# A change to a kernel

A Trainium2 kernel in Tile for eight cores. Each change is traced through the code before it is run; then its result is given, and at the end why.

## The reference

~~~python
import math
import jax, jax.numpy as jnp
from jax import lax
import numpy as np
D_MODEL = 1024
BATCH = 1
SEQ = 256
DEPTH = 2
D_RNN = D_MODEL
RG_HEADS = 4
RG_BLOCK = D_RNN // RG_HEADS
RG_CONV_WIDTH = 4
RG_C = 8.0
D_CONV = D_MODEL
CONV_KERNEL = 31
D_FF = D_MODEL * 7 // 2
N_EXPERTS = 8
TOP_K = 2
D_FF_EXPERT = D_MODEL * 7 // 2
RMS_EPS = 1e-6
LN_EPS = 1e-5
kernel_name = "hybrid_rglru_conformer_moe_trunk"
def rms_norm(x, g):
    x32 = x.astype(jnp.float32)
    y = x32 * lax.rsqrt(jnp.mean(x32 * x32, axis=-1, keepdims=True) + RMS_EPS)
    return (y * g.astype(jnp.float32)).astype(x.dtype)
def layer_norm(x, g, b):
    x32 = x.astype(jnp.float32)
    mu = jnp.mean(x32, axis=-1, keepdims=True)
    xc = x32 - mu
    var = jnp.mean(xc * xc, axis=-1, keepdims=True)
    y = xc * lax.rsqrt(var + LN_EPS) * g.astype(jnp.float32) + b.astype(jnp.float32)
    return y.astype(x.dtype)
def causal_depthwise_conv(x, w, b):
    width, chans = w.shape
    y = lax.conv_general_dilated(
        x, w[:, None, :].astype(x.dtype), window_strides=(1,), padding=[(width - 1, 0)],
        dimension_numbers=("NWC", "WIO", "NWC"), feature_group_count=chans)
    return y + b
def rg_lru(x, gate_a_w, gate_a_b, gate_x_w, gate_x_b, lam):
    bsz, seq, ch = x.shape
    xh = x.reshape(bsz, seq, RG_HEADS, RG_BLOCK)
    r = jax.nn.sigmoid((jnp.einsum("bshi,hij->bshj", xh, gate_a_w) + gate_a_b).astype(jnp.float32))
    i = jax.nn.sigmoid((jnp.einsum("bshi,hij->bshj", xh, gate_x_w) + gate_x_b).astype(jnp.float32))
    r = r.reshape(bsz, seq, ch)
    i = i.reshape(bsz, seq, ch)
    log_a = -RG_C * r * jax.nn.softplus(-lam.astype(jnp.float32))
    a = jnp.exp(log_a)
    mult = jnp.sqrt(-jnp.expm1(2.0 * log_a))
    u = mult * (i * x.astype(jnp.float32))
    def combine(left, right):
        a1, b1 = left
        a2, b2 = right
        return a1 * a2, a2 * b1 + b2
    _, h = lax.associative_scan(combine, (a, u), axis=1)
    return h.astype(x.dtype)
def recurrent_block(h, w_in, conv_w, conv_b, ga_w, ga_b, gx_w, gx_b, lam, w_out):
    proj = jnp.einsum("bsd,dn->bsn", h, w_in)
    y_branch, x_branch = jnp.split(proj, 2, axis=-1)
    y_branch = jax.nn.gelu(y_branch, approximate=True)
    x_branch = causal_depthwise_conv(x_branch, conv_w, conv_b)
    x_branch = rg_lru(x_branch, ga_w, ga_b, gx_w, gx_b, lam)
    return jnp.einsum("bsn,nd->bsd", y_branch * x_branch, w_out)
def conformer_conv_module(h, w_pw1, b_pw1, dw_w, dw_b, ln_g, ln_b, w_pw2, b_pw2):
    u = jnp.einsum("bsd,dn->bsn", h, w_pw1) + b_pw1
    val, gate = jnp.split(u, 2, axis=-1)
    u = val * jax.nn.sigmoid(gate)
    u = causal_depthwise_conv(u, dw_w, dw_b)
    u = layer_norm(u, ln_g, ln_b)
    u = jax.nn.silu(u)
    return jnp.einsum("bsn,nd->bsd", u, w_pw2) + b_pw2
def swiglu(h, w_gate_up, w_down):
    gu = h @ w_gate_up
    g, up = jnp.split(gu, 2, axis=-1)
    return (jax.nn.silu(g) * up) @ w_down
def moe_swiglu(h, router, w_gate_up, w_down):
    bsz, seq, d = h.shape
    hf = h.reshape(bsz * seq, d)
    logits = (hf @ router).astype(jnp.float32)
    vals, idx = lax.top_k(logits, TOP_K)
    weights = jax.nn.softmax(vals, axis=-1)
    gates = jnp.sum(jax.nn.one_hot(idx, N_EXPERTS, dtype=jnp.float32) * weights[..., None], axis=1)
    gates = gates.astype(hf.dtype)
    y = jnp.zeros_like(hf)
    for e in range(N_EXPERTS):
        y = y + gates[:, e:e + 1] * swiglu(hf, w_gate_up[e], w_down[e])
    return y.reshape(bsz, seq, d)
def setup_float32(seed: int = 0) -> dict:
    key = jax.random.key(0)
    ks = jax.random.split(key, 32)
    f32 = jnp.float32
    n_even = (DEPTH + 1) // 2
    n_odd = DEPTH // 2
    def nrm(k, shape, fan_in):
        return jax.random.normal(k, shape, f32) * (fan_in ** -0.5)
    def small(k, shape, scale=0.02):
        return jax.random.normal(k, shape, f32) * scale
    u = jax.random.uniform(ks[11], (n_even, D_RNN), f32, minval=0.9, maxval=0.999)
    rec_lambda = jnp.log(u) - jnp.log1p(-u)
    return {
        "x": jax.random.normal(ks[0], (BATCH, SEQ, D_MODEL), f32),
        "norm_mix": 1.0 + small(ks[1], (DEPTH, D_MODEL)),
        "norm_ffn": 1.0 + small(ks[2], (DEPTH, D_MODEL)),
        "norm_out": 1.0 + small(ks[3], (D_MODEL,)),
        "rec_w_in": nrm(ks[4], (n_even, D_MODEL, 2 * D_RNN), D_MODEL),
        "rec_conv_w": nrm(ks[5], (n_even, RG_CONV_WIDTH, D_RNN), RG_CONV_WIDTH),
        "rec_conv_b": small(ks[6], (n_even, D_RNN)),
        "rec_gate_a_w": nrm(ks[7], (n_even, RG_HEADS, RG_BLOCK, RG_BLOCK), RG_BLOCK),
        "rec_gate_a_b": small(ks[8], (n_even, RG_HEADS, RG_BLOCK)),
        "rec_gate_x_w": nrm(ks[9], (n_even, RG_HEADS, RG_BLOCK, RG_BLOCK), RG_BLOCK),
        "rec_gate_x_b": small(ks[10], (n_even, RG_HEADS, RG_BLOCK)),
        "rec_lambda": rec_lambda,
        "rec_w_out": nrm(ks[12], (n_even, D_RNN, D_MODEL), D_RNN),
        "ffn_w_gate_up": nrm(ks[13], (n_even, D_MODEL, 2 * D_FF), D_MODEL),
        "ffn_w_down": nrm(ks[14], (n_even, D_FF, D_MODEL), D_FF),
        "cnv_w_pw1": nrm(ks[15], (n_odd, D_MODEL, 2 * D_CONV), D_MODEL),
        "cnv_b_pw1": small(ks[16], (n_odd, 2 * D_CONV)),
        "cnv_dw_w": nrm(ks[17], (n_odd, CONV_KERNEL, D_CONV), CONV_KERNEL),
        "cnv_dw_b": small(ks[18], (n_odd, D_CONV)),
        "cnv_ln_g": 1.0 + small(ks[19], (n_odd, D_CONV)),
        "cnv_ln_b": small(ks[20], (n_odd, D_CONV)),
        "cnv_w_pw2": nrm(ks[21], (n_odd, D_CONV, D_MODEL), D_CONV),
        "cnv_b_pw2": small(ks[22], (n_odd, D_MODEL)),
        "moe_router": nrm(ks[23], (n_odd, D_MODEL, N_EXPERTS), D_MODEL),
        "moe_w_gate_up": nrm(ks[24], (n_odd, N_EXPERTS, D_MODEL, 2 * D_FF_EXPERT), D_MODEL),
        "moe_w_down": nrm(ks[25], (n_odd, N_EXPERTS, D_FF_EXPERT, D_MODEL), D_FF_EXPERT),
    }
def reference_float32(x, norm_mix, norm_ffn, norm_out, rec_w_in, rec_conv_w, rec_conv_b,
              rec_gate_a_w, rec_gate_a_b, rec_gate_x_w, rec_gate_x_b, rec_lambda, rec_w_out,
              ffn_w_gate_up, ffn_w_down, cnv_w_pw1, cnv_b_pw1, cnv_dw_w, cnv_dw_b,
              cnv_ln_g, cnv_ln_b, cnv_w_pw2, cnv_b_pw2, moe_router, moe_w_gate_up, moe_w_down):
    h = x
    for layer in range(DEPTH):
        j = layer // 2
        if layer % 2 == 0:
            h = h + recurrent_block(rms_norm(h, norm_mix[layer]), rec_w_in[j], rec_conv_w[j],
                                    rec_conv_b[j], rec_gate_a_w[j], rec_gate_a_b[j],
                                    rec_gate_x_w[j], rec_gate_x_b[j], rec_lambda[j], rec_w_out[j])
            h = h + swiglu(rms_norm(h, norm_ffn[layer]), ffn_w_gate_up[j], ffn_w_down[j])
        else:
            h = h + conformer_conv_module(rms_norm(h, norm_mix[layer]), cnv_w_pw1[j], cnv_b_pw1[j],
                                          cnv_dw_w[j], cnv_dw_b[j], cnv_ln_g[j], cnv_ln_b[j],
                                          cnv_w_pw2[j], cnv_b_pw2[j])
            h = h + moe_swiglu(rms_norm(h, norm_ffn[layer]), moe_router[j], moe_w_gate_up[j],
                               moe_w_down[j])
    return rms_norm(h, norm_out)
_drawn_inputs = setup_float32
def setup_float32(seed=0):
    import zlib
    import numpy as np
    out = dict(_drawn_inputs(seed))
    spreads = {}
    factors = {'norm_out': 27.07,
     'rec_gate_a_b': 8.0,
     'rec_gate_x_b': 8.0,
     'cnv_ln_b': 2.967,
     'cnv_b_pw1': 3.46,
     'cnv_dw_b': 2.718,
     'cnv_ln_g': 2.818}
    for name, (base, spread) in spreads.items():
        noise = np.random.default_rng([zlib.crc32(name.encode()), seed]).standard_normal(out[name].shape)
        drawn = base * np.exp(spread * noise) if base else spread * noise
        out[name] = __import__('jax').numpy.asarray(drawn.astype(out[name].dtype))
    for name, factor in factors.items():
        out[name] = (out[name] * factor).astype(out[name].dtype)
    return out
def setup_inputs():
    return {k: jnp.asarray(v).astype(jnp.bfloat16) for k, v in setup_float32(0).items()}
def reference(**inputs):
    out = reference_float32(**{k: v.astype(jnp.float32) for k, v in inputs.items()})
    return jax.tree.map(lambda v: v.astype(jnp.bfloat16), out)
~~~

## The kernel

This version passes the check below.

~~~python
import concourse.bass as bass
import concourse.tile as tile
from concourse import mybir, masks
BF = mybir.dt.bfloat16
FH = mybir.dt.float16
F32 = mybir.dt.float32
U32 = mybir.dt.uint32
I32 = mybir.dt.int32
A = mybir.AluOpType
ACT = mybir.ActivationFunctionType
ET = mybir.EngineType
PSUM = bass.MemoryType.PSUM
EIGHT = ("core_a", "core_b", "hbm")
HEAD = ("core_a", "core_b")
GROUPS = [list(range(8))]
P = 128
T = 256
CAP = 128
CAPS = (64, 72, 80, 88, 96, 104, 112, 120, 128)
FE = 3584
RMS_EPS = 1e-6
LN_EPS = 1e-5
def input_shard_spec():
    return {
        "rec_gate_a_w": (None, HEAD, None, "hbm"),
        "rec_gate_x_w": (None, HEAD, None, "hbm"),
        "rec_gate_a_b": (None, HEAD, "hbm"),
        "rec_gate_x_b": (None, HEAD, "hbm"),
        "rec_conv_w": (None, None, HEAD),
        "rec_conv_b": (None, HEAD),
        "rec_lambda": (None, EIGHT),
        "rec_w_out": (None, None, EIGHT),
        "ffn_w_down": (None, EIGHT, None),
        "cnv_dw_w": (None, None, EIGHT),
        "cnv_dw_b": (None, EIGHT),
        "moe_w_gate_up": (None, EIGHT, None, None),
        "moe_w_down": (None, EIGHT, None, None),
    }
def kernel(tc, ins, outs):
    with tc.manual_schedule(engines={ET.PE, ET.DVE, ET.Activation, ET.Pool, ET.SP}):
        body(tc, ins, outs)
def body(tc, ins, outs):
    nc = tc.nc
    out = outs[0]
    V, G, S, PE, SP = nc.vector, nc.gpsimd, nc.scalar, nc.tensor, nc.sync
    def exchange(dst, src, repeat=None, rearrange=None):
        with tc.collective(replica_groups=GROUPS, shared_outs=[dst], sems=1) as cc:
            (recv,) = cc.sems
            inc = cc.remote_dma_broadcast_einops(dst, src, remote_sem=recv, repeat=repeat, rearrange=rearrange)
            cc.wait_inc(recv, inc, acquire=[dst])
    def exchange_stats(dst, src, sdst, ssrc):
        with tc.collective(replica_groups=GROUPS, shared_outs=[dst, sdst], sems=2) as cc:
            r0, r1 = cc.sems
            i0 = cc.remote_dma_broadcast_einops(dst, src, remote_sem=r0, repeat="R p f -> S p R f")
            i1 = cc.remote_dma_broadcast_einops(sdst, ssrc(), remote_sem=r1, repeat="R p f -> S p R f")
            cc.wait_inc(r0, i0, acquire=[dst])
            cc.wait_inc(r1, i1, acquire=[sdst])
    def load(out, in_, after=None):
        d = SP.dma_start(out=out, in_=in_)
        if after is not None:
            tc.add_manual_dep(d.ins, after.ins.name, mybir.DependencyInfo(mybir.DependencyClass.Sync, mybir.DependencyReason.DATA), reason="pace")
        return d
    with (
        tc.tile_pool(name="persist", bufs=1) as pool,
        tc.tile_pool(name="work", bufs=1) as work,
        tc.tile_pool(name="region", bufs=1) as region,
        tc.tile_pool(name="psum", bufs=1, space=PSUM) as psum,
    ):
        def ps(tag, dt=F32, n=512):
            return psum.tile([P, n], dt, name="ps_" + tag, tag=tag)
        def at(offset, shape, dt, name):
            return region.tile(shape, dt, name=name, tag=name, offset=offset)
        def slot(tag, shape, dt, name):
            return work.tile(shape, dt, name=name, tag=tag)
        xs = slot("slot0", [P, 2, 1024], BF, "xs")
        for k in range(2):
            load(xs[:, k, :], ins["x"][0, k * P:(k + 1) * P, :])
        pid = nc.partition_id()
        own = pid % 2
        rown = at(72704, [16, P], BF, "rown")
        rowa = at(72704 + 256, [13, P], BF, "rowa")
        S.dma_start(out=rown[:], in_=ins["norm_mix"].rearrange("l (k p) -> (l k) p", p=P))
        ident = work.tile([P, P], BF, name="ident")
        masks.make_identity(nc, ident[:])
        for i in range(2):
            S.dma_start(out=rowa[4 * i:4 * i + 4, :], in_=ins["rec_conv_w"][0][:, i * P:i * P + P])
        G.dma_start(out=rowa[8:10, :], in_=ins["rec_conv_b"][0].rearrange("(k p) -> k p", p=P))
        G.dma_start(out=rowa[10:11, :], in_=ins["rec_gate_a_b"][0])
        G.dma_start(out=rowa[11:12, :], in_=ins["rec_gate_x_b"][0])
        G.dma_start(out=rowa[12:13, :], in_=ins["rec_lambda"][:, :])
        rowb = at(72704 + 512, [68, P], BF, "rowb")
        w_in = ins["rec_w_in"][0].rearrange("(k p) n -> p k n", p=P)
        wx = at(0, [P, 8, T], BF, "wx")
        load(wx[:], w_in[:, :, bass.ds((pid // 2) * T + 1024, T)])
        wy = at(4096, [P, 8, P], BF, "wy")
        load(wy[:], w_in[:, :, bass.ds(pid * P, P)])
        gw = at(22528, [P, 2, 2, P], BF, "gw")
        for g, nm in enumerate(("rec_gate_a_w", "rec_gate_x_w")):
            load(gw[:, g], ins[nm][0, 0].rearrange("(k p) n -> p k n", p=P))
        xo = at(23552, [P, 2, P], BF, "xo")
        load(xo[:], ins["x"][0].rearrange("(k p) n -> p k n", p=P)[:, :, bass.ds(pid * P, P)])
        wout = at(20480, [P, 8, P], BF, "wout")
        load(wout[:], ins["rec_w_out"][0].rearrange("(k p) n -> p k n", p=P))
        load(rowb[0:2, :], ins["cnv_b_pw1"][0].rearrange("(h n) -> h n", h=2)[:, bass.ds(pid * P, P)])
        load(rowb[33:34, :], ins["cnv_dw_b"][:, :])
        load(rowb[66:67, :], ins["cnv_b_pw2"][:, bass.ds(pid * P, P)])
        load(rowb[67:68, :], ins["norm_ffn"][1:2, bass.ds(pid * P, P)])
        fgu = at(6144, [P, 8, 2, 448], BF, "fgu")
        fsrc = ins["ffn_w_gate_up"][0].rearrange("(k p) n -> p k n", p=P)
        for h in range(2):
            load(fgu[:, :, h, :], fsrc[:, :, bass.ds(pid * 448 + FE * h, 448)])
        rt = work.tile([P, 8], BF, name="rt")
        load(rt[:], ins["moe_router"][0, bass.ds(pid * P, P), :])
        gsrc = ins["moe_w_gate_up"][0, 0].rearrange("(k p) (h n) -> p k h n", p=P, h=2)
        dsrc = ins["moe_w_down"][0, 0].rearrange("(k p) n -> p k n", p=P)
        gu = [None] * 7
        wd = [None] * 7
        bulk = []
        for b in range(7):
            bulk += [("g", b, h, q) for q in range(4) for h in range(2)]
            if b:
                bulk += [("d", b - 1, 0, q) for q in range(4)]
        bulk += [("d", 6, 0, q) for q in range(4)]
        def load_bulk(n, after=None):
            for _ in range(n):
                kind, b, h, q = bulk.pop(0)
                if kind == "g":
                    if gu[b] is None:
                        gu[b] = pool.tile([P, 8, 2, 512], BF, name="gu%d" % b) if b < 6 else at(0, [P, 8, 2, 512], BF, "gu6")
                    load(gu[b][:, 2 * q:2 * q + 2, h, :], gsrc[:, 2 * q:2 * q + 2, h, b * 512:b * 512 + 512], after)
                else:
                    if wd[b] is None:
                        wd[b] = at((24576, 32768, 40960, 49152, 57344, 65536, 16384)[b], [P, 4, 1024], BF, "wd%d" % b)
                    load(wd[b][:, q, :], dsrc[:, 4 * b + q, :], after)
                after = None
        load_bulk(2)
        onesb = work.tile([P, P], BF, name="onesb")
        V.memset(onesb[:], 1.0)
        onesf = work.tile([P, P], F32, name="onesf")
        V.memset(onesf[:], 1.0)
        pw = ps("f")
        for _ in range(11):
            PE.matmul(pw[:, 0:P], lhsT=onesb[:], rhs=onesb[:], start=True, stop=True)
        epsc = work.tile([P, 1], F32, name="epsc")
        V.memset(epsc[:], RMS_EPS)
        mhalf = work.tile([P, 2], F32, name="mhalf")
        V.memset(mhalf[:], -0.5)
        identh = work.tile([P, P], FH, name="identh")
        V.tensor_copy(identh[:], ident[:])
        identf = work.tile([P, P], F32, name="identf")
        V.tensor_copy(identf[:], ident[:])
        ident4 = at(24064, [P, P], BF, "ident4")
        V.tensor_scalar(ident4[:], ident[:], 4.0, None, A.mult)
        upper = work.tile([P, P], BF, name="upper")
        G.affine_select(out=upper[:], in_=onesb[:], pattern=[[1, P]], compare_op=A.is_gt, fill=0.0, base=0, channel_multiplier=-1)
        iota = work.tile([P, CAP], FH, name="iota")
        G.iota(iota[:], [[1, CAP]], base=0, channel_multiplier=0, allow_small_or_imprecise_dtypes=True)
        G.dma_start(out=rowb[2:33, :], in_=ins["cnv_dw_w"][0])
        G.dma_start(out=rowb[34:50, :], in_=ins["norm_ffn"].rearrange("l (k p) -> (l k) p", p=P))
        for i, nm in enumerate(("cnv_ln_g", "cnv_ln_b")):
            G.dma_start(out=rowb[50 + 8 * i:58 + 8 * i, :], in_=ins[nm][0].rearrange("(k p) -> k p", p=P))
        limits = work.tile([1, len(CAPS)], F32, name="limits")
        for i, c in enumerate(CAPS):
            V.memset(limits[:, i:i + 1], float(c))
        invh = work.tile([P, P], FH, name="invh")
        V.memset(invh[:], 1.0 / 1024)
        invb = work.tile([P, P], BF, name="invb")
        V.memset(invb[:], 1.0 / 1024)
        fill = work.tile([P, T], BF, name="fill")
        V.memset(fill[:], 0.5)
        def warm(n, src=None, tag="f"):
            pw = ps(tag)
            src = fill[:] if src is None else src
            for _ in range(n):
                PE.matmul(pw[:, 0:T], lhsT=onesb[:] if src.dtype == BF else identh[:], rhs=src, start=True, stop=True)
        def rstd(dst, src, n, eps):
            V.tensor_scalar(dst, src, 1.0 / n, eps, A.mult, A.add)
            np_, w = dst.shape
            G.tensor_tensor(dst, dst, mhalf[:np_, :w], A.pow)
        def spread_diag(r2):
            dd = slot("dd", [P, 2, P], F32, "dd")
            for t in range(2):
                V.tensor_scalar(dd[:, t, :], identf[:], r2[:, t:t + 1], None, A.mult)
            return dd
        def spread(r2, name, o=None, dd=None):
            if dd is None:
                dd = spread_diag(r2)
            pb = ps("m")
            for t in range(2):
                PE.matmul(pb[:, t * P:t * P + P], lhsT=onesf[:], rhs=dd[:, t, :], start=True, stop=True)
            if o is None:
                return pb
            rb = at(o, [P, T], F32, "rb" + name)
            S.copy(rb[:], pb[:, 0:T])
            return (pb, rb) if name == "b" else rb
        veca = work.tile([P, 29], F32, name="veca")
        pv = ps("y0", BF, 1024)
        ss = work.tile([P, 2], F32, name="ss")
        rs = work.tile([P, 2], F32, name="rs")
        col = work.tile([P, 12], F32, name="col")
        junk = slot("slot4", [P, 2, 1024], BF, "junk")
        for t in range(2):
            S.activation(junk[:, t, :], xs[:, t, :], ACT.Square, accum_out=ss[:, t:t + 1])
        xT = slot("slot3", [P, 8, T], FH, "xT")
        pxs = [ps("g", BF, 1024), ps("u", BF, 1024)]
        for t in range(2):
            for k in range(8):
                PE.transpose(pxs[k // 4][:, (k % 4) * T + t * P:(k % 4) * T + t * P + P], xs[:, t, k * P:k * P + P], ident[:])
            if t == 0:
                PE.transpose(pv[:, 0:16], rown[:], ident[:16, :16])
                V.tensor_copy(veca[:, 13:29], pv[:, 0:16])
                for _ in range(4):
                    PE.matmul(pw[:, 0:P], lhsT=onesb[:], rhs=onesb[:], start=True, stop=True)
        pv1 = ps("y1", BF, 1024)
        def gain(k):
            src = pxs[k // 4][:, (k % 4) * T:(k % 4) * T + T]
            if k >= 4:
                S.activation(xT[:, k, :], src, ACT.Copy, scale=veca[:, 13 + k:14 + k])
            else:
                V.tensor_scalar(xT[:, k, :], src, veca[:, 13 + k:14 + k], None, A.mult)
        for k in range(8):
            gain(k)
            if k == 1:
                rstd(rs[:], ss[:], 1024, RMS_EPS)
        px0, px1, py = ps("g2"), ps("u2"), ps("f")
        for k in (0, 4, 1, 5, 2, 6, 3, 7):
            if k == 1:
                PE.transpose(pv1[:, 0:13], rowa[:], ident[:13, :13])
            PE.matmul(px0[:, 0:T], lhsT=wx[:, k, 0:P], rhs=xT[:, k, :], start=(k == 0), stop=(k == 7))
            PE.matmul(px1[:, 0:T], lhsT=wx[:, k, P:T], rhs=xT[:, k, :], start=(k == 0), stop=(k == 7))
        V.tensor_copy(veca[:, 0:13], pv1[:, 0:13])
        V.scalar_tensor_tensor(col[:, 0:1], veca[:, 12:13], -1.0, veca[:, 12:13], A.mult, A.min)
        dgr = at(38912, [P, 8, P], BF, "dgr")
        for i in range(4, 8):
            G.tensor_scalar(dgr[:, i, :], ident[:], veca[:, i:i + 1], None, A.mult)
        rb0 = spread(rs, "x")
        for k in range(8):
            PE.matmul(py[:, 0:T], lhsT=wy[:, k, :], rhs=xT[:, k, :], start=(k == 0), stop=(k == 7))
        for i in range(4):
            V.tensor_scalar(dgr[:, i, :], ident[:], veca[:, i:i + 1], None, A.mult)
        xpad = at(24576, [P, 2, T + 3], FH, "xpad")
        V.memset(xpad[:, :, 0:3], 0.0)
        px0s = at(26656, [P, T], F32, "px0s")
        V.tensor_copy(px0s[:], px0[:, 0:T])
        rbs = at(65536, [P, T], F32, "rbs")
        S.activation(col[:, 1:2], col[:, 0:1], ACT.Exp)
        S.activation(col[:, 2:3], col[:, 1:2], ACT.Ln, bias=1.0)
        S.copy(rbs[:], rb0[:, 0:T])
        S.activation(col[:, 11:12], col[:, 0:1], ACT.Exp)
        V.tensor_tensor(xpad[:, 0, 3:], px0s[:], rb0[:, 0:T], A.mult)
        V.tensor_tensor(xpad[:, 1, 3:], px1[:, 0:T], rbs[:], A.mult)
        yv = at(27680, [P, T], F32, "yv")
        V.tensor_tensor(yv[:], py[:, 0:T], rbs[:], A.mult)
        V.tensor_scalar(col[:, 3:4], veca[:, 12:13], -1.0, 0.0, A.mult, A.max)
        V.tensor_scalar(col[:, 8:10], veca[:, 10:12], 0.5, None, A.mult)
        y2 = at(28704, [P, T], F32, "y2")
        S.activation(y2[:], yv[:], ACT.Square, scale=0.044715 ** 0.5)
        pc = [ps("g"), ps("y0")]
        for h in range(2):
            for j in range(4):
                PE.matmul(pc[h][:, 0:T], lhsT=dgr[:, 4 * h + j, :], rhs=xpad[:, h, j:j + T], start=(j == 0), stop=(j == 3))
        xc = at(25632, [P, 2, T], FH, "xc")
        V.tensor_scalar(xc[:, 0, :], pc[0][:, 0:T], veca[:, 8:9], None, A.add)
        V.scalar_tensor_tensor(y2[:], y2[:], 1.0, yv[:], A.add, A.mult)
        S.activation(xc[:, 1, :], pc[1][:, 0:T], ACT.Identity, bias=veca[:, 9:10])
        pgr, pgi = ps("u"), ps("g2")
        for g, dst in ((0, pgr), (1, pgi)):
            for k in range(2):
                PE.matmul(dst[:, 0:T], lhsT=gw[:, g, k, :], rhs=xc[:, k, :], start=(k == 0), stop=(k == 1))
        V.tensor_tensor(col[:, 4:5], col[:, 2:3], col[:, 3:4], A.add)
        V.tensor_scalar(col[:, 6:7], col[:, 4:5], -8.0, None, A.mult)
        ty = at(29728, [P, T], F32, "ty")
        tr = at(30752, [P, 2, T], F32, "tr")
        S.activation(ty[:], y2[:], ACT.Tanh, scale=0.7978845608028654)
        S.activation(tr[:, 0, :], pgr[:, 0:T], ACT.Tanh, scale=0.5, bias=col[:, 8:9])
        S.activation(tr[:, 1, :], pgi[:, 0:T], ACT.Tanh, scale=0.5, bias=col[:, 9:10])
        a2 = at(33824, [P, T], F32, "a2")
        S.activation(a2[:], tr[:, 0, :], ACT.Exp, scale=col[:, 6:7], bias=col[:, 6:7])
        xcf = at(26656, [P, T], F32, "xcf")
        V.tensor_copy(xcf[:], xc[:, bass.ds(own, 1), :].rearrange("p o t -> p (o t)"))
        u = at(35872, [P, T], F32, "u")
        V.scalar_tensor_tensor(u[:], tr[:, 1, :], 1.0, xcf[:], A.add, A.mult)
        ge2 = at(37920, [P, T], F32, "ge2")
        V.scalar_tensor_tensor(ge2[:], ty[:], 1.0, yv[:], A.add, A.mult)
        mu = at(34848, [P, T], F32, "mu")
        S.activation(mu[:], a2[:], ACT.Sqrt, scale=-1.0, bias=1.0)
        av = at(32800, [P, T], F32, "av")
        S.activation(av[:], a2[:], ACT.Sqrt)
        V.tensor_tensor(u[:], u[:], mu[:], A.mult)
        hs = at(36896, [P, T], F32, "hs")
        V.tensor_tensor_scan(hs[:], av[:], u[:], 0.0, A.mult, A.add)
        yh = at(64512, [P, T], FH, "yh")
        V.tensor_tensor(yh[:], hs[:], ge2[:], A.mult)
        S.activation(col[:, 7:8], col[:, 0:1], ACT.Silu)
        yg = slot("slot2", [P, 8, T], FH, "yg")
        exchange(yg[:], yh[:], repeat="R p f -> S p R f")
        vecb = work.tile([P, 68], F32, name="vecb")
        pv2 = ps("m", BF, 1024)
        warm(36)
        PE.transpose(pv2[:, 0:68], rowb[0:68, :], ident[:68, :68])
        V.tensor_copy(vecb[:], pv2[:, 0:68])
        hg = work.tile([P, 1], F32, name="hg")
        V.tensor_scalar(hg[:], vecb[:, 1:2], 0.5, None, A.mult)
        dgc = at(49152, [P, 31, P], BF, "dgc")
        def taps(a, b):
            for j in range(a, b):
                m = V.tensor_scalar(dgc[:, j, :], ident[:], vecb[:, 2 + j:3 + j], 0.5, A.mult, A.mult)
            return m
        m_p1 = taps(0, 3)
        taps(3, 11)
        wh = work.tile([P, 8], F32, name="wh")
        V.tensor_scalar(wh[:], vecb[:, 25:33], 0.5, None, A.mult)
        blk = work.tile([P, P], F32, name="blk")
        b32 = work.tile([P, 32], F32, name="b32")
        V.tensor_reduce(b32[:], identf[:].rearrange("p (i c) -> p c i", i=4), mybir.AxisListType.X, A.add)
        V.tensor_scalar(blk[:].rearrange("p (j c) -> p j c", j=4), b32[:].unsqueeze(1).to_broadcast([P, 4, 32]), 1.0 / 1024, None, A.mult)
        fold = work.tile([P, 48], FH, name="fold")
        V.memset(fold[:], 0.0)
        comb = work.tile([P, 136], FH, name="comb")
        V.memset(comb[:], 0.0)
        with nc.allow_low_precision("exact: zeros and ones"):
            V.tensor_reduce(fold[:, 16:32], identf[:].rearrange("p (r c) -> p c r", r=8), mybir.AxisListType.X, A.add)
        V.tensor_copy(comb[:, 0:128].rearrange("p (t e) -> p t e", e=8)[:, :, 7], fold[:, 16:32])
        warm(12, yh[:])
        ph = ps("m")
        for t in range(2):
            PE.matmul(ph[:, t * P:t * P + P], lhsT=xo[:, t, :], rhs=ident4[:], start=(t == 0), stop=False)
        for k in range(8):
            m = PE.matmul(ph[:, 0:T], lhsT=wout[:, k, :], rhs=yg[:, k, :], start=False, stop=(k == 7))
            if k == 0:
                m_e1 = m
        h1b = at(65536 + 6720, [P, T], FH, "h1b")
        S.activation(h1b[:], ph[:, 0:T], ACT.Copy, scale=0.25)
        h1g = slot("slot0", [P, 8, T], FH, "h1g")
        sg1 = work.tile([P, 8, 2], F32, name="sg1")
        sg2 = work.tile([P, 8, 2], F32, name="sg2")
        pace = []
        def token_squares(src, name):
            def make():
                sq = at(66560 if name == "1" else 67584, [P, T], BF, "sq" + name)
                S.activation(sq[:], src, ACT.Square)
                pst = ps("y0")
                for t in range(2):
                    PE.matmul(pst[:, t:t + 1], lhsT=sq[:, t * P:t * P + P], rhs=onesb[:, 0:1], start=True, stop=True)
                st = work.tile([P, 2], F32, name="st" + name)
                pace.append(V.tensor_copy(st[:], pst[:, 0:2]))
                return st[:]
            return make
        exchange_stats(h1g[:], h1b[:], sg1[:], token_squares(h1b[:], "1"))
        pw1 = at(57344, [P, 2, 8, P], BF, "pw1")
        psrc = ins["cnv_w_pw1"][0].rearrange("(k p) n -> p k n", p=P)
        fdn = at(40960, [P, 4, 1024], BF, "fdn")
        fdsrc = ins["ffn_w_down"][0, 0:384, :].rearrange("(k p) n -> p k n", p=P)
        load(fdn[:, 0, :], fdsrc[:, 0, :], after=m_p1)
        load(fdn[:, 1, :], fdsrc[:, 1, :])
        taps(11, 19)
        warm(14, h1b[:])
        def token_rstd(sg, name):
            r2 = work.tile([P, 2], F32, name="r2" + name)
            V.tensor_reduce(r2[:], sg[:].rearrange("p r t -> p t r"), mybir.AxisListType.X, A.add)
            rstd(r2[:], r2[:], 1024, RMS_EPS)
            return r2
        hn = slot("slot3", [P, 8, T], FH, "hn")
        for k in range(8):
            V.tensor_scalar(hn[:, k, :], h1g[:, k, :], vecb[:, 34 + k:35 + k], None, A.mult)
        r1 = token_rstd(sg1, "a")
        load(fdn[:, 2, :], fdsrc[:, 2, :], after=pace[0])
        load(fdn[0:64, 3, :], ins["ffn_w_down"][0, 384:448, :])
        load(pw1[:, 1], psrc[:, :, bass.ds(pid * P + 1024, P)])
        load(pw1[:, 0], psrc[:, :, bass.ds(pid * P, P)])
        pw2 = at(0, [P, 8, P], BF, "pw2")
        load(pw2[:], ins["cnv_w_pw2"][0].rearrange("(k p) n -> p k n", p=P)[:, :, bass.ds(pid * P, P)])
        g4 = at(22528, [4, T], BF, "g4")
        load(g4[:], ins["norm_out"].rearrange("(j f) -> j f", j=4))
        load_bulk(10)
        pf = [ps("g"), ps("g2"), ps("u"), ps("u2")]
        for i in range(4):
            for k in range(8):
                if i < 3:
                    for h in range(2):
                        PE.matmul(pf[i][:, h * T:h * T + T], lhsT=fgu[:, k, h, i * P:i * P + P], rhs=hn[:, k, :],
                                  start=(k == 0 and h == 0), stop=(k == 7 and h == 1))
                else:
                    for h in range(2):
                        PE.matmul(pf[3][64 * h:64 * h + 64, 0:T], lhsT=fgu[:, k, h, 384:448], rhs=hn[:, k, :], start=(k == 0), stop=(k == 7))
            if i == 0:
                rb1 = spread(r1, "a", 65536)
        taps(19, 23)
        actf = at(61440, [P, 4, T], FH, "actf")
        gs = slot("slot5", [P, 4, T], F32, "gs")
        us = slot("slot2", [P, 4, T], F32, "us")
        pw1g = at(32768, [P, 2, 8, P], FH, "pw1g")
        for i in range(4):
            m = P if i < 3 else 64
            V.tensor_tensor(gs[0:m, i, :], pf[i][0:m, 0:T], rb1[0:m, :], A.mult)
            S.activation(gs[0:m, i, :], gs[0:m, i, :], ACT.Silu)
            usl = pf[i][:, T:2 * T] if i < 3 else pf[3][64:P, 0:T]
            V.tensor_tensor(us[0:m, i, :], usl, rb1[P - m:P, :], A.mult)
            V.tensor_tensor(actf[0:m, i, :], us[0:m, i, :], gs[0:m, i, :], A.mult)
        part = slot("slot4", [P, 8, T], FH, "part")
        pd = [ps("y0"), ps("y1"), ps("g"), ps("g2"), ps("u")]
        fdv = fdn[:].rearrange("p i (m q) -> p i q m", q=8)
        def fdown(q, i):
            m = P if i < 3 else 64
            bk = q // 2 if q < 7 else 4
            w = 2 if bk < 3 else 1
            PE.matmul(pd[bk][:, (q % w) * T:(q % w) * T + T], lhsT=fdv[0:m, i, q], rhs=actf[0:m, i, :],
                      start=(i == 0 and q % w == 0), stop=(i == 3 and q % w == w - 1))
        for i in range(3):
            for q in range(4):
                fdown(q, i)
        for q in range(4):
            fdown(q, 3)
        for i in range(4):
            fdown(4, i)
            fdown(5, i)
        for q in (6, 7):
            for i in range(4):
                fdown(q, i)
        for bk in range(3):
            o = part[:, 2 * bk:2 * bk + 2, :].rearrange("p a b -> p (a b)")
            if bk == 1:
                V.tensor_copy(o, pd[bk][:])
            else:
                S.copy(o, pd[bk][:])
        V.tensor_copy(part[:, 6, :], pd[3][:, 0:T])
        m_p3 = S.copy(part[:, 7, :], pd[4][:, 0:T])
        prt = slot("slot1", [P, 8, T], FH, "prt")
        with tc.collective(replica_groups=GROUPS, shared_outs=[prt[:]], sems=4) as cc:
            incs = [sum(cc.remote_dma_broadcast_einops(prt[:, q, :], part[:, q, :], remote_sem=cc.sems[i], rearrange="R (S t) f -> S (R t) f")
                        for q in (2 * i, 2 * i + 1)) for i in range(4)]
            for i in range(4):
                cc.wait_inc(cc.sems[i], incs[i], acquire=[prt[:, 2 * i:2 * i + 2, :]])
        s4 = at(70208, [4, 4, 32], BF, "s4")
        V.tensor_copy(s4[:], ident[0:4, 0:4].unsqueeze(2).to_broadcast([4, 4, 32]))
        for k in range(8):
            V.tensor_scalar(pw1g[:, :, k, :], pw1[:, :, k, :], veca[:, 21 + k:22 + k], None, A.mult)
        pgg = ps("y0")
        PE.matmul(pgg[:, 0:T], lhsT=s4[:].rearrange("p a b -> p (a b)"), rhs=g4[:], start=True, stop=True)
        gfo = work.tile([P, T], BF, name="gfo")
        S.copy(gfo[:], pgg[:, 0:T])
        ph2 = ps("m")
        PE.matmul(ph2[:, 0:T], lhsT=identh[:], rhs=h1b[:], start=True, stop=False)
        for q in range(8):
            if q == 6:
                warm(2, part[:, 7, :])
            PE.matmul(ph2[:, 0:T], lhsT=comb[:, 7 - q:135 - q], rhs=prt[:, q, :], start=False, stop=(q == 7))
        h2b = at(65536 + 7232, [P, T], FH, "h2b")
        V.tensor_copy(h2b[:], ph2[:, 0:T])
        h2g = slot("slot2", [P, 8, T], FH, "h2g")
        exchange_stats(h2g[:], h2b[:], sg2[:], token_squares(ph2[:, 0:T], "2"))
        load_bulk(1, after=m_p3)
        warm(13, h2b[:])
        r2 = token_rstd(sg2, "b")
        dd2 = spread_diag(r2)
        load_bulk(11, after=pace[1])
        pvg, pvv = ps("g"), ps("u")
        for k in range(8):
            PE.matmul(pvg[:, 0:T], lhsT=pw1g[:, 1, k, :], rhs=h2g[:, k, :], start=(k == 0), stop=(k == 7))
        def pvv_part(ks):
            for k in ks:
                PE.matmul(pvv[:, 0:T], lhsT=pw1g[:, 0, k, :], rhs=h2g[:, k, :], start=(k == 0), stop=(k == 7))
        pvs = at(65536, [P, T], F32, "pvs")
        S.copy(pvs[:], pvg[:, 0:T])
        pvv_part(range(0, 5))
        pb2, rb2 = spread(r2, "b", 66560 + 2048, dd2)
        pvv_part(range(5, 8))
        warm(8)
        tg = at(66560, [P, T], F32, "tg")
        V.tensor_tensor(tg[:], pvs[:], pb2[:, 0:T], A.mult)
        S.activation(tg[:], tg[:], ACT.Tanh, scale=0.5, bias=hg[:])
        tv = slot("slot1", [P, T], F32, "tv")
        V.tensor_tensor(tv[:], pvv[:, 0:T], rb2[:], A.mult)
        V.tensor_scalar(tv[:], tv[:], vecb[:, 0:1], None, A.add)
        up = at(65536 + 4096, [P, 30 + T], FH, "up")
        V.memset(up[:, 0:30], 0.0)
        V.scalar_tensor_tensor(up[:, 30:], tg[:], 1.0, tv[:], A.add, A.mult)
        pcv = ps("y0")
        for j in range(23):
            PE.matmul(pcv[:, 0:T], lhsT=dgc[:, j, :], rhs=up[:, j:j + T], start=(j == 0), stop=False)
        cacc = [at(65536 + 2048 * (1 - i), [P, T], FH, "cacc%d" % i) for i in range(2)]
        for i in range(8):
            tap, acc = up[:, 23 + i:23 + i + T], cacc[i % 2][:]
            if i < 2:
                V.tensor_scalar(acc, tap, wh[:, i:i + 1], None, A.mult)
            else:
                V.scalar_tensor_tensor(acc, tap, wh[:, i:i + 1], acc, A.mult, A.add)
        for i in range(2):
            PE.matmul(pcv[:, 0:T], lhsT=identh[:], rhs=cacc[i][:], start=False, stop=(i == 1))
        uc = at(65024, [P, T], FH, "uc")
        m_uc = S.activation(uc[:], pcv[:, 0:T], ACT.Identity, bias=vecb[:, 33:34])
        ut = work.tile([P, 8, 32], FH, name="ut")
        exchange(ut[:], uc[:].rearrange("p (s t) -> p s t", s=8), rearrange="R p S f -> S p R f")
        load_bulk(5, after=m_uc)
        rtg = work.tile([P, 8], FH, name="rtg")
        V.tensor_scalar(rtg[:], rt[:], vecb[:, 67:68], None, A.mult)
        pidf = work.tile([P, 1], F32, name="pidf")
        V.tensor_copy(pidf[:], iota[:, bass.ds(pid, 1)])
        S.activation(col[:, 8:9], col[:, 11:12], ACT.Sqrt)
        warm(7, uc[:])
        pl, pq = ps("g"), ps("u")
        for k in range(8):
            PE.matmul(pl[:, 0:32], lhsT=invh[:], rhs=ut[:, k, :], start=(k == 0), stop=(k == 7))
        un = at(65536 + 5696, [P, 8, 32], F32, "un")
        V.tensor_tensor(un[:], ut[:], pl[:, 0:32].unsqueeze(1).to_broadcast([P, 8, 32]), A.subtract)
        usq = at(65536 + 4672, [P, 8, 32], BF, "usq")
        S.activation(usq[:], un[:], ACT.Square)
        ug = slot("slot1", [P, 8, 32], F32, "ug")
        V.tensor_tensor(ug[:], un[:], vecb[:, 50:58].unsqueeze(2).to_broadcast([P, 8, 32]), A.mult)
        warm(8)
        for k in range(8):
            PE.matmul(pq[:, 0:32], lhsT=invb[:], rhs=usq[:, k, :], start=(k == 0), stop=(k == 7))
        warm(10)
        vr = work.tile([P, 2, 32], F32, name="vr")
        V.tensor_scalar(vr[:, 0, :], pq[:, 0:32], 1.0, LN_EPS, A.mult, A.add)
        S.activation(vr[:, 0, :], vr[:, 0, :], ACT.Sqrt)
        S.activation(col[:, 9:10], col[:, 0:1], ACT.Silu)
        V.reciprocal(vr[:, 1, :], vr[:, 0, :])
        V.tensor_tensor(ug[:], ug[:], vr[:, 1, :].unsqueeze(1).to_broadcast([P, 8, 32]), A.mult)
        V.tensor_tensor(ug[:], ug[:], vecb[:, 58:66].unsqueeze(2).to_broadcast([P, 8, 32]), A.add)
        sl = work.tile([P, 8, 32], FH, name="sl")
        m_sl = S.activation(sl[:], ug[:], ACT.Silu)
        slg = slot("slot5", [P, 8, T], FH, "slg")
        slf = sl[:].rearrange("p k t -> p (k t)")
        exchange(slg[:], slf, repeat="R p f -> S p R f")
        load_bulk(3, after=m_sl)
        ph3 = [ps("g2"), ps("u2")]
        hx = h2b[:].rearrange("p (s x t) -> p x s t", s=8, x=2)
        for x in range(2):
            PE.matmul(ph3[x][:, 0:P], lhsT=identh[:], rhs=hx[:, x], start=True, stop=False)
        warm(14, slf)
        slx = slg[:].rearrange("p r (k t) -> p r k t", k=8)
        h3c = work.tile([P, 2, P], FH, name="h3c")
        h3s = work.tile([P, 2, P], BF, name="h3s")
        for x in range(2):
            for k in range(8):
                PE.matmul(ph3[x][:, 0:P], lhsT=pw2[:, k, :], rhs=slx[:, :, k, 16 * x:16 * x + 16], start=False, stop=(k == 7))
        bias = vecb[:, 66:67]
        V.tensor_scalar(h3c[:, 0, :], ph3[0][:, 0:P], bias, None, A.add)
        S.activation(h3s[:, 0, :], h3c[:, 0, :], ACT.Square)
        V.tensor_scalar(h3c[:, 1, :], ph3[1][:, 0:P], bias, None, A.add)
        V.tensor_tensor(h3s[:, 1, :], h3c[:, 1, :], h3c[:, 1, :], A.mult)
        plg, ptr = ps("g"), ps("u", FH, 1024)
        for x in range(2):
            PE.matmul(plg[:, 16 * x:16 * x + 8], lhsT=h3c[:, x, :], rhs=rtg[:], start=True, stop=True)
            PE.transpose(ptr[:, x * P:x * P + P], h3c[:, x, :], identh[:])
            PE.matmul(plg[:, 16 * x + 8:16 * x + 9], lhsT=h3s[:, x, :], rhs=onesb[:, 0:1], start=True, stop=True)
        st9 = work.tile([P, 2, 9], F32, name="st9")
        V.tensor_copy(st9[:], plg[:, 0:32].rearrange("p (x c) -> p x c", x=2)[:, :, 0:9])
        h3r = work.tile([P, T], FH, name="h3r")
        m_p7 = S.copy(h3r[:], ptr[:, 0:T])
        ha = slot("slot0", [P, 8, 2, P], FH, "ha")
        haf = ha[:].rearrange("p r x c -> p r (x c)")
        sg9 = work.tile([P, 8, 18], F32, name="sg9")
        with tc.collective(replica_groups=GROUPS, shared_outs=[haf, sg9[:]], sems=2) as cc:
            rg, rh = cc.sems
            ginc = cc.remote_dma_broadcast_einops(sg9[:], st9[:].rearrange("p x c -> p (x c)"), remote_sem=rg, repeat="R p f -> S p R f")
            inc = cc.remote_dma_broadcast_einops(haf, h3r[:], remote_sem=rh, repeat="R p f -> S p R f")
            cc.wait_inc(rg, ginc, acquire=[sg9[:]])
            cc.wait_inc(rh, inc, acquire=[haf])
        load_bulk(len(bulk), after=m_p7)
        ownm = work.tile([P, 1], F32, name="ownm")
        V.tensor_reduce(ownm[:], identf[:, bass.ds(pid * 16, 16)], mybir.AxisListType.X, A.add)
        osel = work.tile([P, 2, 32], FH, name="osel")
        for x in range(2):
            V.tensor_scalar(osel[:, x, :], fold[:, 16 - 16 * x:48 - 16 * x], ownm[:], None, A.mult)
        warm(18, h3r[:])
        lg = work.tile([P, 2, 9], F32, name="lg")
        V.tensor_reduce(lg[:].rearrange("p x c -> p (x c)"), sg9[:].rearrange("p r c -> p c r"), mybir.AxisListType.X, A.add)
        r3 = work.tile([P, 2], F32, name="r3")
        rstd(r3[:], lg[:, :, 8], 1024, RMS_EPS)
        m8 = work.tile([P, 2, 8], F32, name="m8")
        i8 = work.tile([P, 2, 8], U32, name="i8")
        for x in range(2):
            V.max(m8[:, x, :], lg[:, x, 0:8])
        for x in range(2):
            V.max_index(i8[:, x, :], m8[:, x, :], lg[:, x, 0:8])
        eq = work.tile([P, 2, 2], F32, name="eq")
        V.tensor_copy(eq[:], i8[:, :, 0:2])
        V.tensor_scalar(eq[:], eq[:], pidf[:], None, A.is_equal)
        mk = work.tile([P, 2], BF, name="mk")
        V.tensor_tensor(mk[:], eq[:, :, 0], eq[:, :, 1], A.add)
        mr = work.tile([P, 2], F32, name="mr")
        V.tensor_tensor(mr[:], mk[:], r3[:], A.mult)
        df = work.tile([P, 2], F32, name="df")
        V.tensor_tensor(df[:], m8[:, :, 0], m8[:, :, 1], A.subtract)
        V.tensor_tensor(df[:], df[:], r3[:], A.mult)
        S.activation(df[:], df[:], ACT.Tanh, scale=0.5)
        pp = ps("m")
        PE.matmul(pp[:, 0:2], lhsT=upper[:], rhs=mk[:], start=True, stop=False)
        PE.matmul(pp[:, 1:2], lhsT=onesb[:], rhs=mk[:, 0:1], start=False, stop=False)
        for x in range(2):
            PE.matmul(pp[:, 2:3], lhsT=onesb[:], rhs=mk[:, x:x + 1], start=False, stop=(x == 1))
        warm(6)
        pos = work.tile([P, 3], F32, name="pos")
        V.tensor_copy(pos[:], pp[:, 0:3])
        hT = slot("slot3", [P, 8, CAP], FH, "hT")
        sel = work.tile([P, 2, CAP], FH, name="sel")
        selg = work.tile([P, 2, CAP], FH, name="selg")
        def select(dst, scale):
            for x in range(2):
                V.tensor_scalar(dst[:, x, :], iota[:], pos[:, x:x + 1], scale[:, x:x + 1], A.is_equal, A.mult)
        def gather(banks):
            for h in range(2):
                for i in range(2):
                    c = 4 * h + 2 * i
                    pgt = ps(banks[i][h])
                    for kk in range(2):
                        for x in range(2):
                            PE.matmul(pgt[:, kk * CAP:kk * CAP + CAP], lhsT=ha[:, c + kk, x, :], rhs=sel[:, x, :], start=(x == 0), stop=(x == 1))
                    if c:
                        V.tensor_tensor(hT[:, c:c + 2, :], pgt[:, 0:2 * CAP].rearrange("p (a b) -> p a b", a=2),
                                        vecb[:, 42 + c:44 + c].unsqueeze(2).to_broadcast([P, 2, CAP]), A.mult)
                    else:
                        for kk in range(2):
                            S.activation(hT[:, kk, :], pgt[:, kk * CAP:kk * CAP + CAP], ACT.Copy, scale=vecb[:, 42 + kk:43 + kk])
        select(sel, mr)
        over = work.tile([1, len(CAPS)], F32, name="over")
        V.tensor_scalar(over[:], limits[:], pos[0:1, 2:3], None, A.is_lt)
        arm = work.tile([1, 1], I32, name="arm")
        with nc.allow_low_precision("small integer"):
            V.tensor_reduce(arm[:], over[:], mybir.AxisListType.X, A.add)
        gather((("g", "u"), ("f", "m")))
        gm = work.tile([P, 2], F32, name="gm")
        gd = work.tile([P, 2], F32, name="gd")
        V.tensor_tensor(gd[:], eq[:, :, 0], eq[:, :, 1], A.subtract)
        V.tensor_tensor(gd[:], gd[:], df[:], A.mult)
        V.tensor_tensor(gd[:], gd[:], mk[:], A.add)
        V.tensor_scalar(gm[:], gd[:], 0.5, None, A.mult)
        select(selg, gm)
        sgT = work.tile([P, 2, 2, P], FH, name="sgT")
        sgs = slot("slot5", [P, 2, 512], F32, "sgs")
        ye = slot("slot2", [P, 2, 1024], FH, "ye")
        yo = slot("slot4", [P, 2, 1024], FH, "yo")
        am = [work.tile([P, 512], FH, name="am%d" % i) for i in range(2)]
        def act(b, n, o):
            pgb = ps("g2" if b % 2 == 0 else "g")
            pub = ps("u2" if b % 2 == 0 else "u")
            for h, dst in ((0, pgb), (1, pub)):
                for i in range(4):
                    for k in range(8):
                        PE.matmul(dst[:, i * n:i * n + n], lhsT=gu[b][:, k, h, i * P:i * P + P], rhs=hT[:, k, 0:n], start=(k == 0), stop=(k == 7))
            yield
            S.activation(sgs[:, b % 2, 0:4 * n], pgb[:, 0:4 * n], ACT.Silu)
            V.tensor_tensor(am[b % 2][:, 0:4 * n], sgs[:, b % 2, 0:4 * n], pub[:, 0:4 * n], A.mult)
            yield
        def down(yp, b, n, order):
            for i, h in order:
                PE.matmul(yp[h][:], lhsT=am[b % 2][:, i * n:i * n + CAP], rhs=wd[b][:, i, h * 512:h * 512 + 512],
                          start=(b == 0 and i == 0), stop=(b == 6 and i == 3))
        def down_t(yt, b, n):
            for i in range(4):
                for c in range(8):
                    PE.matmul(yt[c // 4][:, (c % 4) * CAP:(c % 4) * CAP + n], lhsT=wd[b][:, i, c * P:c * P + P],
                              rhs=am[b % 2][:, i * (CAP if b == 1 else n):i * (CAP if b == 1 else n) + n],
                              start=(b == 1 and i == 0 and c % 4 == 0), stop=(b == 5 and i == 3 and c % 4 == 3))
        both = [(i, h) for i in range(4) for h in range(2)]
        def head(yp, o):
            V.memset(yo[:, 0, :], 0.0)
            a = act(0, CAP, o)
            next(a)
            psg = ps("f" if o == 0 else "g", FH, 1024)
            for x in range(2):
                PE.transpose(psg[:, x * P:x * P + P], selg[:, x, :], identh[:])
            next(a)
            V.tensor_copy(sgT[:, o, :, :], psg[:, 0:2 * P].rearrange("p (a b) -> p a b", a=2))
            a = act(1, CAP, o)
            next(a)
            down(yp, 0, CAP, both)
            next(a)
        def rest(yp, n, last, o):
            yts = yo[:, 0, :].rearrange("p (c n) -> p c n", c=8)
            for b in range(2, 7):
                a = act(b, n, o)
                next(a)
                if b == 6:
                    next(a)
                down_t(yt, b - 1, n)
                if b < 6:
                    next(a)
            for h, e in ((0, S.copy), (1, V.tensor_copy)):
                e(yts[:, 4 * h:4 * h + 4, 0:n], yt[h][:].rearrange("p (c n) -> p c n", c=4)[:, :, 0:n])
            def turn(h):
                for c in range(4):
                    PE.matmul(yp[h][:, c * P:c * P + P], lhsT=yts[:, 4 * h + c, :], rhs=identh[:], start=False, stop=False)
            down(yp, 6, n, [(0, 0), (0, 1), (1, 0), (1, 1)])
            turn(0)
            turn(1)
            down(yp, 6, n, [(2, 0), (3, 0), (2, 1), (3, 1)])
            S.copy(ye[0:n, o, 0:512], yp[0][0:n, :])
            V.tensor_copy(ye[0:n, o, 512:1024], yp[1][0:n, :])
            if last:
                for x in range(2):
                    for j in range(4):
                        PE.matmul(yt[0][32 * j:32 * j + 32, 0:T], lhsT=osel[:, x, :], rhs=ha[:, 2 * j:2 * j + 2, x, :], start=(x == 0), stop=False)
                scatter(n, o, 0)
                scatter(n, o, 1)
                S.activation(col[:, 8:9], col[:, 11:12], ACT.Sqrt)
        def scatter(n, o, h):
            for x in range(2):
                po = ps(("g", "g2", "u", "u2")[2 * x + h])
                for i in range(o + 1):
                    m = P if i < o else n
                    PE.matmul(po[:], lhsT=sgT[0:m, i, x, :], rhs=ye[0:m, i, h * 512:h * 512 + 512], start=(i == 0), stop=(i == o))
                if x:
                    V.tensor_copy(yo[:, x, h * 512:h * 512 + 512], po[:])
                else:
                    S.copy(yo[:, x, h * 512:h * 512 + 512], po[:])
        dispatch = {e: nc.values_load(arm[0:1, 0:1], engines=[e], min_val=0, max_val=len(CAPS)) for e in (ET.PE, ET.DVE, ET.Activation)}
        hint = tc.switch_hint(dispatch, len(CAPS) + 1, "expert")
        yp = [ps("y0"), ps("y1")]
        head(yp, 0)
        yt = [ps("f"), ps("m")]
        for case in tc.Switch(dispatch, len(CAPS) + 1, hint):
            if case < len(CAPS):
                rest(yp, CAPS[case], True, 0)
            else:
                rest(yp, CAP, False, 0)
                V.tensor_scalar(pos[:], pos[:], -float(CAP), None, A.add)
                select(sel, mr)
                gather((("g", "u"), ("g2", "u2")))
                select(selg, gm)
                head(yp, 1)
                rest(yp, CAP, True, 1)
        yr = slot("slot1", [P, 2, 1024], FH, "yr")
        with tc.collective(replica_groups=GROUPS, shared_outs=[yr[:]], sems=1) as cc:
            (recv,) = cc.sems
            inc = sum(cc.remote_dma_broadcast_einops(yr[:, x, 512 * h:512 * h + 512], yo[:, x, 512 * h:512 * h + 512], remote_sem=recv,
                                                     rearrange="R (S t) f -> S (R t) f") for h in range(2) for x in range(2))
            cc.wait_inc(recv, inc, acquire=[yr[:]])
        pf3 = yt[0]
        for x in range(2):
            for j in range(4):
                PE.matmul(pf3[32 * j:32 * j + 32, 0:T], lhsT=fold[:, 16 - 16 * x:48 - 16 * x], rhs=yr[:, x, j * T:j * T + T], start=False, stop=(x == 1))
        s3 = work.tile([P, 1], F32, name="s3")
        jk = slot("dd", [P, T], F32, "jk")
        S.activation(jk[:], pf3[:, 0:T], ACT.Square, accum_out=s3[:])
        pr = ps("y1")
        PE.matmul(pr[:, 0:1], lhsT=blk[:], rhs=s3[:], start=True, stop=True)
        r4 = work.tile([P, 1], F32, name="r4")
        S.activation(s3[:], pr[:, 0:1], ACT.Sqrt, bias=epsc[:])
        V.reciprocal(r4[:], s3[:])
        of = work.tile([P, T], BF, name="of")
        V.scalar_tensor_tensor(of[:], pf3[:, 0:T], r4[:], gfo[:], A.mult, A.mult)
        oa = slot("slot2", [P, 8, T], BF, "oa")
        with tc.collective(replica_groups=GROUPS, shared_outs=[oa[:]], sems=4) as cc:
            incs = [cc.remote_dma_broadcast_einops(oa[32 * i:32 * i + 32], of[32 * i:32 * i + 32, :], remote_sem=cc.sems[i], repeat="R p f -> S p R f")
                    for i in range(4)]
            for i in range(4):
                cc.wait_inc(cc.sems[i], incs[i], acquire=[oa[32 * i:32 * i + 32]])
        for j in range(4):
            (nc.sync, nc.scalar)[j % 2].dma_start(
                out=out[0].rearrange("(r t) n -> t r n", r=8)[:, :, j * T:j * T + T], in_=oa[32 * j:32 * j + 32, :, :])
~~~

## The check

Each version is built for the chip and then run in the instruction-level simulator with its race detector on. The run must end, and the outputs must be finite and agree with the reference within bounds. A version can fail by a data race, a semaphore race, a deadlock, NaN or inf, wrong values, a read of memory that it has not written, or a refusal by the build. The simulator fills memory that was never written with NaN and refuses most reads of bytes that still belong to an earlier tile. Tile gives a tile its slot at its first write; tiles of one tag take their slots in the order in which the code first writes them, while other ready work may be reordered; a deadlock over slots is found when the kernel is built.

## Change 1, to the kernel above

~~~diff
--- before.py
+++ after.py
@@ -652,7 +652,7 @@
             for i in range(4):
                 for c in range(8):
                     PE.matmul(yt[c // 4][:, (c % 4) * CAP:(c % 4) * CAP + n], lhsT=wd[b][:, i, c * P:c * P + P],
-                              rhs=am[b % 2][:, i * (CAP if b == 1 else n):i * (CAP if b == 1 else n) + n],
+                              rhs=am[b % 2][:, i * n:i * n + n],
                               start=(b == 1 and i == 0 and c % 4 == 0), stop=(b == 5 and i == 3 and c % 4 == 3))
         both = [(i, h) for i in range(4) for h in range(2)]
         def head(yp, o):
@@ -664,12 +664,18 @@
                 PE.transpose(psg[:, x * P:x * P + P], selg[:, x, :], identh[:])
             next(a)
             V.tensor_copy(sgT[:, o, :, :], psg[:, 0:2 * P].rearrange("p (a b) -> p a b", a=2))
-            a = act(1, CAP, o)
-            next(a)
+            pgb, pub = ps("g"), ps("u")
+            for h, dst in ((0, pgb), (1, pub)):
+                for k in range(8):
+                    PE.matmul(dst[:], lhsT=hT[:, k, :], rhs=gu[1][:, k, h, :], start=(k == 0), stop=(k == 7))
+            S.activation(sgs[:, 1, :], pgb[:], ACT.Silu)
+            V.tensor_tensor(am[1][:], sgs[:, 1, :], pub[:], A.mult)
             down(yp, 0, CAP, both)
-            next(a)
         def rest(yp, n, last, o):
             yts = yo[:, 0, :].rearrange("p (c n) -> p c n", c=8)
+            for i in range(4):
+                PE.matmul(yt[0][:, i * n:i * n + n], lhsT=am[1][:, i * P:i * P + P], rhs=identh[:, 0:n], start=True, stop=True)
+            S.copy(am[1][:, 0:4 * n], yt[0][:, 0:4 * n])
             for b in range(2, 7):
                 a = act(b, n, o)
                 next(a)
~~~

### Trace

**Step 1. The diff, hunk by hunk.**
- Hunk 1: `down_t` now slices `am[b % 2]` with stride `n` for every block. Block 1 used stride `CAP` before.
- Hunk 2a, in `head`: `act(1, CAP, o)` is replaced by inline code. It uses tags "g" and "u", `hT` as stationary, `gu[1]` as moving, `sgs[:, 1, :]` and `am[1][:]`.
- Hunk 2b, in `rest`: four matmuls of `am[1]` against `identh[:, 0:n]` go into `yt[0]` (tag "f"), followed by `S.copy` back into `am[1][:, 0:4 * n]`.
- Semaphores, pool tags and tile shapes are not otherwise altered.

**Step 2. Layout made in `head`.**
`PE.matmul(dst[:], lhsT=hT[:, k, :], rhs=gu[1][:, k, h, :], ...)` computes lhsT.T @ rhs. The stationary is [128 channels, 128 tokens] and the moving operand is [128 channels, 512 features]. The output is [128 tokens, 512 features] in F32, which is 2048 bytes per partition.

The Trainium skill's PSUM page limits one matmul output to one 2 KiB bank, and 512 fp32 fills it exactly. For h=0, k=0 starts, k=1..6 accumulate, and k=7 stops. h=1 does the same in the other bank. Each bank holds one group, so no `start` wipes a neighbour's partial sum.

The operand pair is fp16 with bf16. `act` uses the same pair in swapped roles, and both operands are 2-byte floats in SBUF. Nothing printed restricts which of the two is stationary.

**Step 3. Do the bytes of `hT` exist for all 128 tokens?**
`gather` writes `hT[:, c:c + 2, :]` or `hT[:, kk, :]` at full CAP width, for c = 0, 2, 4, 6. A column whose index matches no position gets an all-zero `sel` column. The product is therefore zero and not NaN, and Silu(0) times 0 is 0. All rows of `am[1]` are finite, and `V.tensor_tensor(am[1][:], ...)` writes all 512 columns. Its PSUM inputs number one (`pub`), since `sgs` lies in SBUF.

**Step 4. Slots of "g" and "u" in `head`.**
With o=0, `psg` is on "f". The earlier holders of "g" and "u" come from `gather((("g", "u"), ("f", "m")))`, and their readers come earlier in the code.

With o=1, `psg = ps("g", FH, 1024)` holds "g", and its reader `V.tensor_copy(sgT[:, o, :, :], ...)` is issued before the new `ps("g")` is first written. The DVE copy depends on the PE transposes, which precede the new matmuls on PE. Could that close a cycle? The copy needs nothing later on PE, so it does not.

Block 0's `am[0]` is computed by the second `next(a)` before these lines. `down(yp, 0, CAP, both)` then needs only `am[0]` and `wd[0]`. Moving Silu ahead of it in the code leaves ACT waiting on PE matmuls that are already ahead in PE's order.

**Step 5. The turn in `rest`.**
`PE.matmul(yt[0][:, i * n:i * n + n], lhsT=am[1][:, i * P:i * P + P], rhs=identh[:, 0:n], ...)` gives out[m, j] = am[1][j, 128i+m], for token j and feature 128i+m.
- n=64: i=0 writes columns 0..63, i=1 64..127, i=3 192..255. The copy covers 0..255.
- n=96: i=2 writes 192..287 and i=3 ends at 384, and the copy covers 0..383.
- n=128: i=3 writes 384..511, which ends exactly at the bank's end.

All columns read by `S.copy` are written. Each matmul has its own `start=True`, which clears the bank's bits but not its data. No later matmul accumulates on these columns, so i=0..2 keep their values.

Every product is a value times one plus zeros, so the fp16 round trip is exact. Tokens n..127 are dropped. They are zero in cases below the last, because the case is chosen with `limits` at or above the count.

**Step 6. Does `down_t` meet that layout?**
For b=1 it reads `am[1][:, i * n:i * n + n]`. i=0 at n=64 is 0..63 and i=3 is 192..255, the same ranges the copy wrote. Partition m of slice i is feature 128i+m. `wd[1][:, i, ...]` holds row 128·(4+i)+m of `moe_w_down`, which is feature 512+128i+m. `gu[1]` starts at column 512, so the features agree.

Blocks 2 to 5 used stride `n` already, and `act` writes `4 * n` columns for them. The old `CAP` stride has no remaining user that expects it.

**Step 7. `yt[0]` serves as scratch and then as accumulator: do bits or data remain?**
In `down_t`, the first matmul on the bank (b=1, i=0, c=0) has `start=True`. By the PSUM page it clears the bits of the whole bank on every written quadrant, and M=128 covers all four quadrants. c=1, 2, 3 then find clear bits and overwrite, and i=1 accumulates. The scratch values do not leak into the sums. At n=64, columns 64..127 of each c keep scratch values, but the reader takes `[:, :, 0:n]`. The later `osel` matmuls with `start=(x == 0)` overwrite columns 0..255.

Bank timing: PE writes the scratch, ACT reads it, and PE writes it again in `down_t`. All accesses go through one tile object, so the read-after-write and write-after-read pairs are tracked, which covers same-bank ordering between two engines. PE does `act(2)` on "g2" and "u2" in between, which are other banks.

**Step 8. Reuse of `am[1]` in place.**
V writes it in `head`, PE reads it, ACT overwrites the first 4n columns, and PE reads again. ACT's write needs the matmul results, the last of which follows all four reads on PE, and matmuls complete in program order. Columns 4n..511 remain token-major, but block 1 reads only up to 4n. At b=3, V rewrites 0..4n after `down_t(yt, 1, n)` issued at b=2, another tracked pair.

What about the wide read `i * n:i * n + CAP` in `down`? It is used for b=0 and b=6, both on `am[0]`, which the edit leaves alone.

**Step 9. The Switch and the overflow case.**
`yt` is bound before the cases run. Tag "f" passes from `psg`, whose reader is the `sgT` copy, to `yt[0]` at the first turn matmul inside a case. In the last case, `rest(yp, CAP, False, 0)` finishes reading `yt[0]` into `yts`. `head(yp, 1)` then writes all of `am[1]` and the second `rest` turns it. `sel` and `hT` are rewritten before that `head`, so the second set of tokens flows through the same path. Only PE, ACT and DVE are involved, the engines of `dispatch`.

**Step 10. Weighing.**
No step leaves a fault open. The riskiest new access is the scratch use of `yt[0]` before it becomes an accumulator. It is closed by `start=(b == 1 and i == 0 and c % 4 == 0)`, together with the tracked ACT read. The second riskiest is the stride, closed by `S.copy(am[1][:, 0:4 * n], yt[0][:, 0:4 * n])`. The forecast is that the version passes.

Verdict before the run: it passes the check (chance of passing: 90 in 100).

### Result

The version passed the check.

## Why change 1 passed

A near version gave wrong values:

~~~text
AssertionError: relative error 8.089020e-02 > 2e-2
assert 0.08089019543340882 < 0.02
~~~

From that version to this one:

~~~diff
--- before.py
+++ after.py
@@ -653,5 +653,5 @@
                 for c in range(8):
                     PE.matmul(yt[c // 4][:, (c % 4) * CAP:(c % 4) * CAP + n], lhsT=wd[b][:, i, c * P:c * P + P],
-                              rhs=am[b % 2][:, i * (CAP if b == 1 else n):i * (CAP if b == 1 else n) + n],
+                              rhs=am[b % 2][:, i * n:i * n + n],
                               start=(b == 1 and i == 0 and c % 4 == 0), stop=(b == 5 and i == 3 and c % 4 == 3))
         both = [(i, h) for i in range(4) for h in range(2)]
~~~

The packing made by the turn and the stride read by `down_t` could most easily have disagreed. In `rest`, the four matmuls write `yt[0][:, i * n:i * n + n]` and `S.copy(am[1][:, 0:4 * n], ...)` puts feature block i at columns i·n to i·n+n−1. `rhs=am[b % 2][:, i * n:i * n + n]` reads exactly those.

The near version kept `CAP` for block 1. At n=64 its i=1 read takes columns 128..191, the packed i=2 features. Its i=2 and i=3 reads take 256..319 and 384..447, token-major leftovers from `head`. All are initialised and finite, so the only symptom is "relative error 8.089020e-02 > 2e-2". The message names no line, but this slice is the sole difference between the versions. At n=128 both strides agree, so a case below 128 ran on at least one core; which one is not printed. In the passing kernel before the change, `act(1, CAP, o)` wrote block 1 at stride `CAP`, so `CAP` was right there.

The scratch in `yt[0]` is harmless: by the PSUM page, the `start` at b=1, i=0, c=0 clears the bank's bits, so c=1 to 3 overwrite. The rule on strides comes from the code.

On a chip. No chip run of this version is shown, and a pass in the simulator leaves that open.

The trace in hindsight. Step 6 decided it, by matching the copied ranges to the ranges `down_t` reads. Step 7 has one false detail: "At n=64, columns 64..127 of each c keep scratch values". The scratch covers columns 0..255 of `yt[0]`, so only c=0 (64..127) and c=1 (192..255) keep it; c=2 and c=3 there, and all of `yt[1]`, never held any. The `[:, :, 0:n]` read makes this harmless.

Step 2 closed the operand pairing on "Nothing printed restricts"; `down` already pairs fp16 `lhsT=am` with bf16 `rhs=wd`, and the build accepted the new matmuls. The result also settles the doubt in step 4 about a slot cycle at build. That the overflow case of step 9 ran is not shown.

To carry over. When a change repacks a buffer with a case-dependent stride, recompute every reader's slice at a case where that stride differs from the old constant, since finite leftovers in the same tile hide a mismatch from every check but the comparison.
